# A change to a kernel

A Trainium2 kernel in Tile. Each change is traced through the code before it is run; then its result is given, and at the end why.

## The inputs

From the reference program:

~~~python
D_MODEL = 1024
BATCH = 1
SEQ = 256
DEPTH = 1
EPS = 1e-6
NEG = -1e30
SGU_WIDTH = 1024
SGU_GROUPS = 8
SGU_GROUP_DIM = SGU_WIDTH // SGU_GROUPS
CHUNK = 128
ATT_HEADS = 8
ATT_HEAD_DIM = 128
ATT_WIDTH = ATT_HEADS * ATT_HEAD_DIM
MOBA_BLOCK = 256
MOBA_TOPK = 3
Q_BLOCK = 64
NUM_BUCKETS = 32
MAX_DISTANCE = 128
IN_WIDTH = 2 * SGU_WIDTH + 3 * ATT_WIDTH
N_BRANCH = 2
MEM_LEN = 256
X_HEADS = 4
X_HEAD_DIM = 128
X_WIDTH = X_HEADS * X_HEAD_DIM
N_GROUPS = 8
EXPERTS_PER_GROUP = 8
N_EXPERTS = N_GROUPS * EXPERTS_PER_GROUP
TOP_K_EXPERTS = 2
EXPERT_HIDDEN = 512
MOE_BLOCK = 256
kernel_name = 'hybrid_sgu_moba_hmoe_block'
_drawn_inputs = setup_inputs
def setup_inputs(seed: int = 0) -> dict:
    key = jax.random.key(seed)
    ks = jax.random.split(key, 32)
    f32 = jnp.float32
    L = DEPTH
    D = D_MODEL
    def nrm(k, shape, scale):
        return jax.random.normal(k, shape, f32) * scale
    return {
        'x': nrm(ks[0], (BATCH, SEQ, D), 1.0),
        'mem': nrm(ks[1], (BATCH, MEM_LEN, D), 1.0),
        'norm_mix': 1.0 + nrm(ks[2], (L, D), 0.1),
        'w_in': nrm(ks[3], (L, D, IN_WIDTH), D ** -0.5),
        'w_gate': nrm(ks[4], (L, D, N_BRANCH * D), D ** -0.5),
        'b_gate': nrm(ks[5], (L, N_BRANCH * D), 0.1),
        'sgu_norm': 1.0 + nrm(ks[6], (L, SGU_WIDTH), 0.1),
        'w_spatial': nrm(ks[7], (L, SGU_GROUPS, CHUNK, CHUNK), CHUNK ** -0.5),
        'b_spatial': 1.0 + nrm(ks[8], (L, SGU_GROUPS, CHUNK), 0.1),
        'w_branch_a': nrm(ks[9], (L, SGU_WIDTH, D), SGU_WIDTH ** -0.5),
        'w_branch_b': nrm(ks[10], (L, ATT_WIDTH, D), ATT_WIDTH ** -0.5),
        'rel_bias': nrm(ks[11], (NUM_BUCKETS, ATT_HEADS), 0.3),
        'w_o': nrm(ks[12], (L, D, D), D ** -0.5),
        'norm_x': 1.0 + nrm(ks[13], (L, D), 0.1),
        'norm_mem': 1.0 + nrm(ks[14], (L, D), 0.1),
        'w_xq': nrm(ks[15], (L, D, X_WIDTH), D ** -0.5),
        'w_xkv': nrm(ks[16], (L, D, 2 * X_WIDTH), D ** -0.5),
        'w_xo': nrm(ks[17], (L, X_WIDTH, D), X_WIDTH ** -0.5),
        'norm_ffn': 1.0 + nrm(ks[18], (L, D), 0.1),
        'w_router_group': nrm(ks[19], (L, D, N_GROUPS), D ** -0.5),
        'b_router_group': nrm(ks[20], (L, N_GROUPS), 0.01),
        'w_router_expert': nrm(ks[21], (L, D, N_EXPERTS), D ** -0.5),
        'b_router_expert': nrm(ks[22], (L, N_EXPERTS), 0.01),
        'w_e_gate': nrm(ks[23], (L, N_EXPERTS, D, EXPERT_HIDDEN), D ** -0.5),
        'w_e_up': nrm(ks[24], (L, N_EXPERTS, D, EXPERT_HIDDEN), D ** -0.5),
        'w_e_down': nrm(ks[25], (L, N_EXPERTS, EXPERT_HIDDEN, D), EXPERT_HIDDEN ** -0.5),
        'norm_final': 1.0 + nrm(ks[26], (D,), 0.1),
    }
def setup_inputs(seed=0):
    import zlib
    import numpy as np
    out = dict(_drawn_inputs(seed))
    spreads = {}
    factors = {'norm_x': 3.729, 'b_router_group': 12.647, 'b_router_expert': 7.508}
    for name, (base, spread) in spreads.items():
        noise = np.random.default_rng([zlib.crc32(name.encode()), seed]).standard_normal(out[name].shape)
        drawn = base * np.exp(spread * noise) if base else spread * noise
        out[name] = jnp.asarray(drawn.astype(out[name].dtype))
    for name, factor in factors.items():
        out[name] = (out[name] * factor).astype(out[name].dtype)
    return out
~~~

## The kernel

This version passes the check below. Parts that the changes do not touch are left out, as marked.

~~~python
import math
from contextlib import ExitStack
import numpy as np
import concourse.bass as bass
import concourse.tile as tile
from concourse import mybir
from concourse.masks import make_identity
from concourse._compat import with_exitstack
F32 = mybir.dt.float32
F32R = mybir.dt.float32r
BF16 = mybir.dt.bfloat16
I32 = mybir.dt.int32
AF = mybir.ActivationFunctionType
ALU = mybir.AluOpType
AX = mybir.AxisListType
PSUM = bass.MemoryType.PSUM
DRAM = bass.MemoryType.DRAM
P = 128
D = 1024
T = 256
KC = D // P
EPS = 1e-6
NEG = -1e30
NE, NG, EPG = 64, 8, 8
EH = 512
SLOTS = 32
GE = 4
NGRP = NE // GE
HEADS, XHEADS = 8, 4
NBIG = 20
NBIG2 = 3
WARM0, WARM = 11, 16
CAPS = (9, 12, 14, 15, 13)
SPLIT_BUFS, SPLIT_K = 3, 4
MAGIC = float(0x5F3759DF)
PACKED = [("v", 4), ("u", 4), ("wa", 4), ("g", 8), ("k", 4), ("q", 4), ("va", 4), ("wb", 4), ("wo", 4),
          ("xk", 2), ("xq", 2), ("xv", 2), ("xo", 2)]
def _dense_index(name, i):
    base = 0
    for n, c in PACKED:
        if n == name:
            return base + i
        base += c
ORDER = [(n, i) for n, c in (("v", 4), ("u", 4), ("g", 8), ("va", 4)) for i in range(c)]
# ... lines 45 to 48 left out
def block_kernel(ctx, tc, x, xt, mem, memt, wp, par, wrp, brt, wsp, bsp, rel, oneh, gfin, weg, weu, wed, out):
    nc = tc.nc
    V, S, G, PE = nc.vector, nc.scalar, nc.gpsimd, nc.tensor
    const = ctx.enter_context(tc.tile_pool(name="const", bufs=1))
    big = ctx.enter_context(tc.tile_pool(name="big", bufs=NBIG))
    dram = ctx.enter_context(tc.tile_pool(name="dram", bufs=1, space=DRAM))
    live = {"w": 0, "a": 0, "x": 0}
    made = [0]
    extra = []
    def slot(name, shape=(P, 2048), dtype=F32, kind="a"):
        live[kind] += 1
        made[0] += 1
        assert live["w"] + live["a"] <= NBIG, (name, live)
        pool = extra[0] if kind == "x" else big
        return pool.tile(list(shape), dtype, tag="big", name=f"{name}_{made[0]}")
    def drop(n=1, kind="a"):
        live[kind] -= n
    pieces = [(wp[_dense_index(name, i)], (P, 2048)) for name, i in ORDER]
    def up_pieces(w, g, h):
        ws = w[g * GE:(g + 1) * GE].rearrange("e (p k) n -> p e k n", p=P)[:, :, 4 * h:4 * h + 4, :]
        if g == 0 and h == 0 and w is weg:
            return [(ws[:, :, k], (P, GE, EH)) for k in range(4)]
        return [(ws[:, e], (P, 4, EH)) for e in range(GE)]
    def down_pieces(g):
        ws = wed[g * GE:(g + 1) * GE].rearrange("e (j p) n -> p e j n", p=P)
        if g + 1 < NGRP:
            return [(ws[:, e, 2 * h:2 * h + 2], (P, 2, D)) for h in range(2) for e in range(GE)]
        halves = [(ws[:, e, 2 * h:2 * h + 2, n * 512:(n + 1) * 512], (P, 2, 512))
                  for n in range(2) for h in range(2 - n) for e in range(GE)]
        return halves + [(ws[:, e, j, 512:], (P, 512)) for j in (2, 3) for e in range(GE)]
    for g in range(NGRP):
        for h in range(2):
            pieces += up_pieces(weg, g, h) + up_pieces(weu, g, h)
        pieces += down_pieces(g)
    loaded = {}
    nxt, used, cap = [0], [0], [6]
    def pump():
        while nxt[0] < len(pieces):
            if extra and live["x"] < NBIG2:
                kind = "x"
            elif live["w"] < cap[0] and live["w"] + live["a"] < NBIG:
                kind = "w"
            else:
                break
            src, shape = pieces[nxt[0]]
            t = slot("w", shape, kind=kind)
            nc.sync.dma_start(t, src)
            loaded[nxt[0]] = (t, kind)
            nxt[0] += 1
    taken = []
    def take():
        i = used[0]
        used[0] += 1
        t, kind = loaded.pop(i)
        taken.append(kind)
        return t
    def done():
        while taken:
            live[taken.pop()] -= 1
        pump()
    h = const.tile([P, 2, D], F32, name="h")
    prm = const.tile([P, 56], F32, name="prm")
    nc.sync.dma_start(prm, par)
    g_mix, g_x, g_mem, g_sgu, g_ffn, b_gate = (
        prm[:, 0:8], prm[:, 8:16], prm[:, 16:24], prm[:, 24:32], prm[:, 32:40], prm[:, 40:56])
    xT = slot("xT", (P, KC, T))
    for c in range(4):
        if c % 2 == 0:
            loaded[c // 2] = (slot("w", kind="w"), "w")
        cs = slice(c % 2 * 1024, c % 2 * 1024 + 1024)
        nc.sync.dma_start(xT[:, 2 * c:2 * c + 2], xt[:, 2 * c:2 * c + 2])
        nc.sync.dma_start(loaded[c // 2][0][:, cs], pieces[c // 2][0][:, cs])
    nxt[0] = 2
    cap[0] = 3
    pump()
    nc.sync.dma_start(h, x.rearrange("(t p) d -> p t d", p=P))
    cap[0] = 6
    pump()
    ident = const.tile([P, P], F32, name="ident")
    make_identity(nc, ident)
    ss4, ss3 = const.tile([P, 2, 2], F32, name="ss4"), const.tile([P, 2], F32, name="ss3")
    lg = const.tile([P, 2, 72], F32, name="lg")
    brB = const.tile([P, 72], F32, name="brB")
    warm = const.tile([P, 1], F32, name="warm")
    S.activation(warm, ident[:, 0:1], AF.Gelu_apprx_tanh)
    def keep_warm(ps, n):
        for _ in range(n):
            PE.matmul(ps[:, :P], ident, ident, start=True, stop=True)
    def rsqrt_of(pool, ss, n, name, rest=None):
        w = ss.shape[1]
        m = pool.tile([P, w], F32, tag="rs_m", name="rs_m", bufs=2)
        m3 = pool.tile([P, w], F32, tag="rs_3", name="rs_3", bufs=2)
        t = pool.tile([P, w], F32, tag="rs_t", name="rs_t", bufs=2)
        u = pool.tile([P, w], F32, tag="rs_u", name="rs_u", bufs=2)
        y = pool.tile([P, w], F32, tag=name, name=name, bufs=1)
        if rest is None:
            V.tensor_scalar(m, ss, 1.0 / n, EPS, op0=ALU.mult, op1=ALU.add)
        else:
            V.scalar_tensor_tensor(m, ss, 1.0 / n, rest, op0=ALU.mult, op1=ALU.add)
        V.tensor_scalar(y.bitcast(I32), m.bitcast(I32), -0.5, MAGIC, op0=ALU.mult, op1=ALU.add)
        V.tensor_scalar(m3, m, -27.0 / 1024.0, None, op0=ALU.mult)
        def squared(by):
            for c in range(w):
                cs = slice(c, c + 1)
                V.scalar_tensor_tensor(t[:, cs], y[:, cs], y[:, cs], by[:, cs], op0=ALU.mult, op1=ALU.mult)
        squared(m)
        V.scalar_tensor_tensor(u, t, -10.0 / 3.0, t, op0=ALU.add, op1=ALU.mult)
        V.scalar_tensor_tensor(y, u, 5.0, y, op0=ALU.add, op1=ALU.mult)
        squared(m3)
        V.scalar_tensor_tensor(y, t, 0.5625, y, op0=ALU.add, op1=ALU.mult)
        return y
    with ExitStack() as ph:
        spl = ph.enter_context(tc.tile_pool(name="spl", bufs=SPLIT_BUFS))
        sm = ph.enter_context(tc.tile_pool(name="sm", bufs=2))
        acc = ph.enter_context(tc.tile_pool(name="acc", bufs=4, space=PSUM))
        tpp = ph.enter_context(tc.tile_pool(name="tpp", bufs=2, space=PSUM))
        atp = ph.enter_context(tc.tile_pool(name="atp", bufs=2, space=PSUM))
        def one(name, shape, dtype=F32):
            return sm.tile(list(shape), dtype, tag=name, name=name, bufs=1)
        newest = [None, None]
        def after_split():
            both = ExitStack()
            for ins in newest:
                both.enter_context(tc.issue_after(ins.ins))
            return both
        def split(src, shape):
            hi = spl.tile(shape, F32R, tag="hi", name="hi")
            lo = spl.tile(shape, F32R, tag="lo", name="lo")
            newest[0] = S.activation(hi, src, AF.Copy)
            newest[1] = V.tensor_sub(lo, src, hi.bitcast(F32))
            return hi, lo
        def parts(hi, lo, src, scale=None):
            if scale is None:
                a = S.activation(hi, src, AF.Copy)
                v = V.tensor_sub(lo, src, hi.bitcast(F32))
            else:
                a = S.activation(hi, src, AF.Copy, scale=scale)
                v = V.scalar_tensor_tensor(lo, src, scale, hi.bitcast(F32), op0=ALU.mult, op1=ALU.subtract)
            return a, v
        def to_features(xs, gam, hi, lo):
            for kp in range(KC // 2):
                tp = tpp.tile([P, 2, T], F32, tag="tp", name="tp")
                for j in range(2):
                    k = 2 * kp + j
                    for t in range(2):
                        PE.transpose(tp[:, j, t * P:(t + 1) * P], xs[:, t, k * P:(k + 1) * P], ident)
                for j in range(2):
                    k = 2 * kp + j
                    parts(hi[:, k], lo[:, k], tp[:, j], gam[:, k:k + 1])
        def mx_tile(name):
            return sm.tile([P, 2, T], F32, tag="mx", name=name, bufs=3)
        def squares(src, ss):
            junk = mx_tile("junk")
            S.activation(junk.rearrange("p a b -> p (a b)").bitcast(BF16), src, AF.Square, accum_out=ss)
        def row_of(r, name):
            rp = tpp.tile([P, T], F32, tag="tp", name="rp")
            for t in range(2):
                PE.matmul(rp[:, t * P:(t + 1) * P], r[:, t:t + 1].to_broadcast([P, P]), ident, start=True, stop=True)
            row = sm.tile([P, T], F32, tag="row", name=name, bufs=1)
            S.activation(row, rp, AF.Copy)
            return row[:, None, :].to_broadcast([P, 2, T])
        def feature_out(c, xh, xl, evac):
            w = take().rearrange("p (k n) -> p k n", k=KC)
            ps = acc.tile([P, 2, T], F32, tag="acc", name="acc")
            for m in range(2):
                for k0 in range(0, KC, 2 * SPLIT_K):
                    wh, wl = split(w[:, k0:k0 + 2 * SPLIT_K, m * P:(m + 1) * P], [P, 2 * SPLIT_K, P])
                    for k in range(k0, k0 + 2 * SPLIT_K):
                        PE.matmul(ps[:, m], wh[:, k - k0], xh[:, k], start=(k == 0), stop=False)
                        PE.matmul(ps[:, m], wh[:, k - k0], xl[:, k], start=False, stop=False)
                        PE.matmul(ps[:, m], wl[:, k - k0], xh[:, k], start=False, stop=(k == KC - 1))
            done()
            evac(c, ps)
        def token_out(c, kpieces, xh, xl, evac, before=None):
            ps = [acc.tile([P, 512], F32, tag="acc", name="acc") for _ in range(2)]
# ... lines 224 to 241 left out
        if WARM0:
            keep_warm(acc.tile([P, 512], F32, tag="acc", name="idle"), WARM0)
        xh, xl = slot("xh", (P, KC, T), F32R), slot("xl", (P, KC, T), F32R)
        rows = {}
        def x_parts(k0, k1):
            for k in range(k0, k1):
                rows["last"] = parts(xh[:, k], xl[:, k], xT[:, k], g_mix[:, k:k + 1])
# ... lines 249 to 254 left out
        G.affine_select(wspt, wspt, pattern=[[0, 8], [1, P]], compare_op=ALU.is_ge, fill=0.0, base=0,
                        channel_multiplier=-1)
        vg = slot("vg", (P, 2, D))
        ssv = one("ssv", [P, 2])
        def v_evac(c, t, ps):
            S.activation(vg[:, t, c * 512:(c + 1) * 512], ps, AF.Gelu_apprx_tanh, scale=rows["x"][:, t:t + 1])
        def input_rms():
            ssx = one("ssx", [P, 2])
            for t in range(2):
                squares(h[:, t], ssx[:, t:t + 1])
            rows["x"] = rsqrt_of(sm, ssx, D, "rx")
            rows["xB"] = row_of(rows["x"], "rxB")
# ... lines 267 to 270 left out
        def between(k):
            if k == 4:
                with after_split():
                    input_rms()
                    for t in range(2):
                        v_evac(0, t, ps0[t])
# ... lines 277 to 284 left out
        def u_evac(c, ps):
            t = mx_tile("ut")
            V.tensor_tensor(t, ps, rxB, op=ALU.mult)
            S.activation(uT[:, 2 * c:2 * c + 2], t, AF.Gelu_apprx_tanh)
# ... lines 289 to 291 left out
        oht = sm.tile([P, 384], F32, tag="s", name="oht", bufs=4)[:32]
        nc.sync.dma_start(relt, rel)
        nc.sync.dma_start(oht, oneh)
        bp = atp.tile([HEADS, 384], F32, tag="at", name="bp")
        PE.matmul(bp, relt, oht, start=True, stop=True)
        bs = sm.tile([P, 384], F32, tag="s", name="bs", bufs=4)[:HEADS]
        V.tensor_copy(bs[:, :256], bp[:, :256])
        V.memset(bs[:, 256:], NEG)
        brow = dram.tile([HEADS, 384], F32, name="brow")
        skew = dram.tile([HEADS, P, 384], F32, name="skew")
        bias = slot("bias", (P, HEADS, 256))
        nc.sync.dma_start(brow, bs)
        nc.sync.dma_start(skew, bass.AP(tensor=brow.tensor, offset=brow.offset, ap=[[384, HEADS], [0, P], [1, 384]]))
        nc.sync.dma_start(bias, bass.AP(tensor=skew.tensor, offset=skew.offset + 127,
                                        ap=[[383, P], [P * 384, HEADS], [1, 256]]))
        gates = [slot("g0", (P, KC, T)), slot("g1", (P, KC, T))]
        def gate_evac(c, ps):
            t = mx_tile("gt")
            V.tensor_tensor(t, ps, rxB, op=ALU.mult)
            for m in range(2):
                k = 2 * c + m
                S.activation(gates[k // 8][:, k % 8], t[:, m], AF.Sigmoid, bias=b_gate[:, k:k + 1])
        uh, ul = slot("uh", (P, KC, T), F32R), slot("ul", (P, KC, T), F32R)
        def sgu_mix(gp):
            mp = atp.tile([P, 2, T], F32, tag="at", name="mp")
# ... lines 317 to 333 left out
        def va_evac(c, t, ps):
            S.activation(va[:, t, c * 512:(c + 1) * 512], ps, AF.Copy, scale=rx[:, t:t + 1])
# ... lines 336 to 339 left out
        def k_evac(c, ps):
            V.tensor_tensor(kT[:, 2 * c:2 * c + 2], ps, rxB, op=ALU.mult)
        def q_evac(c, ps):
            V.tensor_tensor(qT[:, 2 * c:2 * c + 2], ps, rxB, op=ALU.mult)
# ... lines 344 to 346 left out
        def scores(hd):
            sp = atp.tile([P, 384], F32, tag="at", name="sp")
            PE.matmul(sp[:, :256], qT[:, hd, P:], kT[:, hd, :], start=True, stop=True)
            PE.matmul(sp[:, 256:], qT[:, hd, :P], kT[:, hd, :P], start=True, stop=True)
            s = sm.tile([P, 384], F32, tag="s", name="s", bufs=4)
            V.scalar_tensor_tensor(s[:, :256], sp[:, :256], sc, bias[:, hd], op0=ALU.mult, op1=ALU.add)
            V.scalar_tensor_tensor(s[:, 256:], sp[:, 256:], sc, bias[:, hd, P:], op0=ALU.mult, op1=ALU.add)
            nm = sm.tile([P, 2], F32, tag="nm", name="nm")
            V.tensor_reduce(nm[:, 0:1], s[:, :256], axis=AX.X, op=ALU.max, negate=True)
            V.tensor_reduce(nm[:, 1:2], s[:, 256:], axis=AX.X, op=ALU.max, negate=True)
            su = sm.tile([P, 2], F32, tag="su", name="su")
            S.activation(s[:, :256], s[:, :256], AF.Exp, bias=nm[:, 0:1], accum_out=su[:, 0:1])
            S.activation(s[:, 256:], s[:, 256:], AF.Exp, bias=nm[:, 1:2], accum_out=su[:, 1:2])
            ri = sm.tile([P, 2], F32, tag="ri", name="ri")
# ... lines 361 to 364 left out
        def mix_values(hd):
            s = probs.pop(hd)
            pt = tpp.tile([P, 384], F32, tag="tp", name="pt")
            PE.transpose(pt[:, :P], s[:, 256:], ident)
            PE.transpose(pt[:, P:256], s[:, :P], ident)
            PE.transpose(pt[:, 256:], s[:, P:256], ident)
            pT = sm.tile([P, 384], F32, tag="s", name="pT", bufs=4)
            S.activation(pT, pt, AF.Copy)
            op = atp.tile([P, T], F32, tag="at", name="op")
            PE.matmul(op, va[:, 0, hd * P:(hd + 1) * P], pT[:, :256], start=True, stop=False)
            PE.matmul(op[:, P:], va[:, 1, hd * P:(hd + 1) * P], pT[:, 256:], start=False, stop=True)
            parts(ah[:, hd], al[:, hd], op)
        def ya_evac(c, ps):
            cs = slice(2 * c, 2 * c + 2)
            V.tensor_mul(gates[0][:, cs], gates[0][:, cs], ps)
# ... lines 380 to 401 left out
        def merge(c, ps):
            cs = slice(2 * c, 2 * c + 2)
            t = mx_tile("mt")
            V.tensor_mul(t, ps, gates[1][:, cs])
            V.tensor_add(t, t, gates[0][:, cs])
            parts(mh[:, cs], ml[:, cs], t)
# ... lines 408 to 410 left out
        def add_h(c, t, ps):
            V.tensor_add(h[:, t, c * 512:(c + 1) * 512], h[:, t, c * 512:(c + 1) * 512], ps)
# ... lines 413 to 429 left out
        def kx_evac(c, ps):
            V.tensor_tensor(kxT[:, 2 * c:2 * c + 2], ps, rmB, op=ALU.mult)
# ... lines 432 to 441 left out
        V.tensor_scalar(rys, ry, sc, None, op0=ALU.mult)
        qx = slot("qx")[:, :1024].rearrange("p (h t) -> p h t", h=XHEADS)
        wr = []
        for n in range(2):
            half = sm.tile([P, 384], F32, tag="s", name="wr", bufs=4)[:, :4 * 72].rearrange("p (k n) -> p k n", k=4)
# ... lines 447 to 450 left out
        def xscores(hd):
            sp = atp.tile([P, 2, T], F32, tag="at", name="xsp")
            for t in range(2):
                PE.matmul(sp[:, t], qx[:, hd, t * P:(t + 1) * P], kxT[:, hd], start=True, stop=True)
            nm = sm.tile([P, 2], F32, tag="nm", name="xnm")
# ... lines 456 to 458 left out
            su = sm.tile([P, 2], F32, tag="su", name="xsu")
# ... lines 460 to 462 left out
            ri = sm.tile([P, 2], F32, tag="ri", name="xri")
# ... lines 464 to 476 left out
        for hd in range(XHEADS):
            pr = probs.pop(hd)
            pt = tpp.tile([P, 2, T], F32, tag="tp", name="xpt")
# ... lines 480 to 484 left out
            op = atp.tile([P, T], F32, tag="at", name="xop")
# ... lines 486 to 489 left out
        lps = [atp.tile([P, 72], F32, tag="at", name="lp") for _ in range(2)]
        def h3_squares(n):
            for t in range(2):
                junk = acc.tile([P, 512], F32, tag="acc", name="junk3")
                S.activation(junk, h[:, t, n * 512:(n + 1) * 512], AF.Square, accum_out=ss4[:, t, n:n + 1])
        def turn(kp):
            tp = tpp.tile([P, 2, T], F32, tag="tp", name="tp3")
            turned[kp] = mx_tile("x3T")
            for j in range(2):
                k = 2 * kp + j
                for t in range(2):
                    PE.transpose(tp[:, j, t * P:(t + 1) * P], h[:, t, k * P:(k + 1) * P], ident)
                if j == 0:
                    V.tensor_scalar(turned[kp][:, j], tp[:, j], g_ffn[:, k:k + 1], None, op0=ALU.mult)
                else:
                    S.activation(turned[kp][:, j], tp[:, j], AF.Copy, scale=g_ffn[:, k:k + 1])
        turned = {}
        def logits(kp):
            for j in range(2):
                k = 2 * kp + j
                for t in range(2):
                    mm = PE.matmul(lps[t], turned[kp][:, j, t * P:(t + 1) * P], wr[k],
                                   start=(k == 0), stop=(k == KC - 1))
            return mm
        def between(k):
            if k:
                turn(0)
                turn(1)
                h3_squares(0)
                V.tensor_scalar(ss3, ss4[:, :, 0], 1.0 / D, EPS, op0=ALU.mult, op1=ALU.add)
# ... lines 520 to 529 left out
        mm = logits(3)
        for t in range(2):
            V.scalar_tensor_tensor(lg[:, t], lps[t], r3[:, t:t + 1], brB, op0=ALU.mult, op1=ALU.add)
        if WARM:
            with tc.issue_after(mm.ins):
                keep_warm(acc.tile([P, 512], F32, tag="acc", name="idle"), WARM)
    extra.append(ctx.enter_context(tc.tile_pool(name="big2", bufs=NBIG2)))
    mo = ctx.enter_context(tc.tile_pool(name="mo", bufs=1))
    ps_g = ctx.enter_context(tc.tile_pool(name="ps_g", bufs=1, space=PSUM))
    ps_u = ctx.enter_context(tc.tile_pool(name="ps_u", bufs=1, space=PSUM))
    ps_a = ctx.enter_context(tc.tile_pool(name="ps_a", bufs=1, space=PSUM))
    ps_t = ctx.enter_context(tc.tile_pool(name="ps_t", bufs=2, space=PSUM))
    def mt(name, shape, dtype=F32, bufs=1):
        return mo.tile(list(shape), dtype, tag=name, name=name, bufs=bufs)
    pump()
    iom = mt("iom", [P, 2, 8])
    G.iota(iom, pattern=[[0, 2], [-1, 8]], base=8, channel_multiplier=0, allow_small_or_imprecise_dtypes=True)
    low = mt("low", [P, 8, 8])
    G.memset(low, 1.0)
    G.affine_select(low, low, pattern=[[1, 8], [-1, 8]], compare_op=ALU.is_gt, fill=0.0, base=0, channel_multiplier=0)
    ios = mt("ios", [P, SLOTS])
    G.iota(ios, pattern=[[1, SLOTS]], base=1, channel_multiplier=0, allow_small_or_imprecise_dtypes=True)
    io128 = mt("io128", [P, P])
    G.iota(io128, pattern=[[1, P]], base=1, channel_multiplier=0, allow_small_or_imprecise_dtypes=True)
    io64 = mt("io64", [P, NE])
    G.iota(io64, pattern=[[-1, NE]], base=NE, channel_multiplier=0, allow_small_or_imprecise_dtypes=True)
    tri = mt("tri", [P, 2, P], BF16)
    G.memset(tri, 1.0)
# ... lines 558 to 560 left out
    def bc8(a):
        return a.to_broadcast([P, 2, 8])
    gm = mt("gm", [P, 2, 1])
    V.tensor_reduce(gm, gl, axis=AX.X, op=ALU.max)
    gc = mt("gc", [P, 2, 8])
    V.tensor_tensor(gc, gl, bc8(gm), op=ALU.is_ge)
    V.tensor_mul(gc, gc, iom)
    gb = mt("gb", [P, 2, 1])
    V.tensor_reduce(gb, gc, axis=AX.X, op=ALU.max)
    og = mt("og", [P, 2, 8])
    V.tensor_tensor(og, gc, bc8(gb), op=ALU.is_equal)
# ... lines 572 to 575 left out
    V.tensor_tensor(ev, el.rearrange("p t (g j) -> p t g j", g=8), og[:, :, :, None].to_broadcast(sq8), op=ALU.mult)
    V.tensor_reduce(es, ev.rearrange("p t g j -> p t j g"), axis=AX.X, op=ALU.add)
    mine, other = es[:, :, :, None].to_broadcast(sq8), es[:, :, None, :].to_broadcast(sq8)
    V.tensor_tensor(ev, other, mine, op=ALU.is_equal)
    V.tensor_tensor(ev2[:, :, :, 1], other, mine, op=ALU.is_gt)
    V.tensor_tensor(ev, ev, low[:, None, :, :].to_broadcast(sq8), op=ALU.mult)
    V.tensor_reduce(ahead, ev2.rearrange("p t j a i -> p t j (a i)"), axis=AX.X, op=ALU.add)
    wt = mt("wt", [P, 2, NE])
    ab = mt("ab", [P, 2, NE], BF16)
# ... lines 585 to 587 left out
    rp = ps_u.tile([P, 3, NE], F32, tag="u", name="rp")
    PE.matmul(rp[:, 0], tri[:, 1], ab[:, 0], start=True, stop=True)
    PE.matmul(rp[:, 1], tri[:, 0], ab[:, 0], start=True, stop=False)
    PE.matmul(rp[:, 1], tri[:, 1], ab[:, 1], start=False, stop=True)
    PE.matmul(rp[:, 2], tri[:, 0], ab[:, 0], start=True, stop=False)
    PE.matmul(rp[:, 2], tri[:, 0], ab[:, 1], start=False, stop=True)
    rk = mt("rk", [P, 2, NE])
    def pick(g):
        gt = mt("gt", [P, 2, P])
        for t in range(2):
            x = rk[:, t, g * GE:(g + 1) * GE]
            V.tensor_tensor(gt[:, t].rearrange("p (e s) -> p e s", e=GE), x[:, :, None].to_broadcast([P, GE, SLOTS]),
                            ios[:, None, :].to_broadcast([P, GE, SLOTS]), op=ALU.is_equal)
        return gt
    for es_ in (slice(0, GE), slice(GE, NE)):
        V.scalar_tensor_tensor(rk[:, :, es_], rp[:, 0:2, es_], 1.0, ab[:, :, es_], op0=ALU.add, op1=ALU.mult)
        if es_.start == 0:
            gt = pick(0)
    g3b = g_ffn[:, :, None].to_broadcast([P, KC, P])
    def gather_chunks(xg, gt, k0, size):
        ks = slice(k0, k0 + size)
        xp = ps_t.tile([P, size, P], F32, tag="t", name="xp")
        for k in range(size):
            for t in range(2):
                PE.matmul(xp[:, k], h[:, t, (k0 + k) * P:(k0 + k + 1) * P], gt[:, t], start=(t == 0), stop=(t == 1))
        V.tensor_tensor(xg[:, ks], xp, g3b[:, ks], op=ALU.mult)
    def gather(gt):
        xg = mt("xg", [P, KC, P])
        for k0 in (0, 4):
            gather_chunks(xg, gt, k0, 4)
        return xg
    def by_slot(gt, gw):
        cp = ps_t.tile([P, T + 1], F32, tag="t", name="cp")
        for t in range(2):
            PE.transpose(cp[:, t * P:(t + 1) * P], gw[:, t], ident)
        for t in range(2):
            PE.matmul(cp[:, T:], gt[:, t], r3[:, t:t + 1], start=(t == 0), stop=(t == 1))
        cw = mt("cw", [P, T + 1], bufs=2)
        S.activation(cw, cp, AF.Copy)
        return cw
    def weigh(g, gt):
        gw = mt("gw", [P, 2, P])
        for t in range(2):
            w = wt[:, t, g * GE:(g + 1) * GE]
            G.tensor_tensor(gw[:, t].rearrange("p (e s) -> p e s", e=GE),
                            gt[:, t].rearrange("p (e s) -> p e s", e=GE),
                            w[:, :, None].to_broadcast([P, GE, SLOTS]), op=ALU.mult)
        return by_slot(gt, gw)
    silu = [None]
    def hidden(ws, pg, pu, cw):
        sg, hd, hT = ws[:, 0:512], ws[:, 512:1024], ws[:, 1024:1536].rearrange("p (j n) -> p j n", j=4)
        silu[0] = S.activation(sg, pg, AF.Silu, scale=cw[:, T:])
        V.scalar_tensor_tensor(hd, pu, cw[:, T:], sg, op0=ALU.mult, op1=ALU.mult)
        hp = ps_t.tile([P, 4, P], F32, tag="t", name="hp")
        for j in range(4):
            PE.transpose(hp[:, j], hd[:, j * P:(j + 1) * P], ident)
        S.activation(hT, hp, AF.Copy)
        return hT
    y_acc = [[ps_a.tile([P, 512], F32, tag=f"a{t}{n}", name=f"a{t}{n}") for n in range(2)] for t in range(2)]
    def combine(ws, py, cw, n, first=False, last=True):
        ns = slice(n * 512, (n + 1) * 512)
        S.activation(ws[:, ns], py[n], AF.Copy)
        for t in range(2):
            mm = PE.matmul(y_acc[t][n], cw[:, t * P:(t + 1) * P], ws[:, ns], start=first, stop=last)
        return mm
    xg = mt("xg", [P, KC, P])
    for k0 in (0, 2):
        gather_chunks(xg, gt, k0, 2)
    ge = mt("ge", [P, 2, 8])
    gz = mt("gz", [P, 2, 1])
    V.tensor_tensor(ge, gl, bc8(gm), op=ALU.subtract)
    S.activation(ge, ge, AF.Exp)
    V.tensor_reduce(gz, ge, axis=AX.X, op=ALU.add)
    m1, t8 = mt("m1", [P, 2, 1]), mt("t8", [P, 2, 8])
    V.tensor_reduce(m1, es, axis=AX.X, op=ALU.max)
    V.tensor_tensor(t8, es, bc8(m1), op=ALU.subtract)
    S.activation(t8, t8, AF.Exp)
    V.scalar_tensor_tensor(t8, ahead, 1.5, t8, op0=ALU.is_lt, op1=ALU.mult)
    w1 = mt("w1", [P, 2, 1])
    V.tensor_reduce(w1, t8, axis=AX.X, op=ALU.add)
    V.tensor_mul(w1, w1, gz)
    V.reciprocal(w1, w1)
    V.tensor_mul(t8, t8, bc8(w1))
    V.tensor_tensor(wt.rearrange("p t (g j) -> p t g j", g=8), og[:, :, :, None].to_broadcast(sq8),
                    t8[:, :, None, :].to_broadcast(sq8), op=ALU.mult)
    jobs = mt("jobs", [P, NE])
    job2 = mt("job2", [P, NE])
    V.tensor_scalar(jobs, rp[:, 2], float(SLOTS), None, op0=ALU.is_gt)
    V.tensor_scalar(job2, rp[:, 2], float(SLOTS + P), None, op0=ALU.is_gt)
    V.tensor_add(jobs, jobs, job2)
    njf = mt("njf", [P, 1])
    V.tensor_reduce(njf, jobs, axis=AX.X, op=ALU.add)
    nji = mt("nji", [P, 1], I32)
    V.tensor_copy(nji, njf)
    ssf = mt("ssf", [P, 2, 2])
    sf, root = mt("sf", [P, 2]), mt("root", [P, 2])
    eps = mt("eps", [P, 1])
    eps_root = mt("eps_root", [P, 1])
    G.memset(eps, EPS)
    def finish(t, n):
        ns = slice(n * 512, (n + 1) * 512)
        hp = h[:, t].rearrange("q (k p) -> q p k", k=KC)[:, n * 64:(n + 1) * 64, :]
        V.tensor_tensor(hn[:, t, ns].rearrange("q (p k) -> q p k", k=KC), hp,
                        y_acc[t][n].rearrange("q (p k) -> q p k", k=KC), op=ALU.add)
        if t == 0:
            S.activation(fo[:, t, ns], hn[:, t, ns], AF.Square, accum_out=ssf[:, t, n:n + 1])
        else:
            V.scalar_tensor_tensor(fo[:, t, ns], hn[:, t, ns], 1.0, hn[:, t, ns], op0=ALU.mult, op1=ALU.mult,
                                   accum_out=ssf[:, t, n:n + 1])
        G.tensor_mul(hg[:, t, ns], hn[:, t, ns], gf[:, ns])
    def finish_root():
        V.tensor_add(sf, ssf[:, :, 0], ssf[:, :, 1])
        S.activation(root, sf, AF.Sqrt, scale=1.0 / D, bias=eps)
    gps = []
    for g in range(NGRP):
        final = g + 1 == NGRP
        cap[0] = NBIG - (1 if g + 4 < NGRP else 5)
        if g + 4 == NGRP:
            gfr = slot("gf")
        if g + 3 == NGRP:
            nc.sync.dma_start(gfr[0:1, D:], gfin)
        if g + 2 == NGRP:
            gf = gfr[:, :D]
            V.memset(gf[0:1, :P], 1.0)
            for n in range(2):
                gp = ps_t.tile([P, 512], F32, tag="t", name="gp")
                PE.matmul(gp, gf[0:1, :P], gfr[0:1, D + n * 512:D + (n + 1) * 512], start=True, stop=True)
                gps.append(gp)
            for n in range(2):
                S.activation(gf[:, n * 512:(n + 1) * 512], gps[n], AF.Copy)
        pg = ps_g.tile([P, EH], F32, tag="g", name="pg")
        pu = ps_u.tile([P, EH], F32, tag="u", name="pu")
        for hh in range(2):
            for po_ in (pg, pu):
                by_chunk = g == 0 and hh == 0 and po_ is pg
                wg = [] if by_chunk else [take() for _ in range(GE)]
                for k in range(4):
                    if by_chunk:
                        wk = take()
                    for e in range(GE):
                        es_ = slice(SLOTS * e, SLOTS * (e + 1))
                        PE.matmul(po_[es_], xg[:, 4 * hh + k, es_], wk[:, e] if by_chunk else wg[e][:, k],
                                  start=(hh == 0 and k == 0), stop=(hh == 1 and k == 3))
                    if by_chunk:
                        done()
                        if k in (1, 3):
                            gather_chunks(xg, gt, k + 3, 2)
                if not by_chunk:
                    done()
        if g == 0:
            cw = weigh(0, gt)
        ws = slot("ws")
        hT = hidden(ws, pg, pu, cw)
        cw_now = cw
        if not final:
            gt = pick(g + 1)
            xg, cw = gather(gt), weigh(g + 1, gt)
        else:
            fo, hg, hn = slot("fo", (P, 2, D)), slot("hg", (P, 2, D)), slot("hn", (P, 2, D))
        py = [ps_t.tile([P, 512], F32, tag="t", name="py") for _ in range(2)]
        def down(j, n, wd):
            for e in range(GE):
                es_ = slice(SLOTS * e, SLOTS * (e + 1))
                PE.matmul(py[n][es_], hT[:, j, es_], wd[e], start=(j == 0), stop=(j == 3))
        if not final:
            for hh in range(2):
                wd = [take() for _ in range(GE)]
                for j in range(2):
                    for n in range(2):
                        down(2 * hh + j, n, [w[:, j, n * 512:(n + 1) * 512] for w in wd])
                done()
            for n in range(2):
                combine(ws, py, cw_now, n, g == 0, False)
        else:
            for hh in range(2):
                wd = [take() for _ in range(GE)]
                for j in range(2):
                    down(2 * hh + j, 0, [w[:, j] for w in wd])
                done()
            mm = combine(ws, py, cw_now, 0)
            for t in range(2):
                finish(t, 0)
            with tc.issue_after(silu[0].ins):
                S.activation(eps_root, eps, AF.Sqrt)
            with tc.issue_after(mm.ins):
                wd = [take() for _ in range(GE)]
                for j in range(2):
                    down(j, 1, [w[:, j] for w in wd])
                done()
                for j in range(2, 4):
                    down(j, 1, [take() for _ in range(GE)])
                done()
                combine(ws, py, cw_now, 1)
                for t in range(2):
                    finish(t, 1)
            finish_root()
        drop()
        pump()
    nj = nc.values_load(nji[0:1, 0:1], min_val=0, max_val=16)
    with tc.If(nj > 0):
        with tc.For_i(0, nj, 1):
            e64 = mt("ev2", [P, 2, 8, 2, 8]).rearrange("p a b c d -> p (a b c d)")
            c64, o64, t64 = (e64[:, i * NE:(i + 1) * NE] for i in range(3))
            V.tensor_scalar(c64, jobs, 0.0, None, op0=ALU.is_gt)
            V.tensor_mul(c64, c64, io64)
            b64 = mt("b64", [P, 1])
            V.tensor_reduce(b64, c64, axis=AX.X, op=ALU.max)
            V.tensor_scalar(o64, c64, b64, None, op0=ALU.is_equal)
            base = mt("base", [P, 1])
            V.tensor_mul(t64, o64, jobs)
            V.tensor_reduce(base, t64, axis=AX.X, op=ALU.add)
            V.tensor_scalar(base, base, float(P), float(SLOTS - P), op0=ALU.mult, op1=ALU.add)
            V.tensor_sub(jobs, jobs, o64)
            eif, eii = mt("eif", [P, 1]), mt("eii", [P, 1], I32)
            V.tensor_scalar(eif, b64, -1.0, float(NE), op0=ALU.mult, op1=ALU.add)
            V.tensor_copy(eii, eif)
            ei = nc.values_load(eii[0:1, 0:1], engines=(mybir.EngineType.SP,), min_val=0, max_val=NE - 1)
            gt, gw = mt("gt", [P, 2, P]), mt("gw", [P, 2, P])
            re_, we_ = mt("re", [P, 2]), mt("we", [P, 2])
            for t in range(2):
                V.tensor_mul(t64, rk[:, t], o64)
                V.tensor_reduce(re_[:, t:t + 1], t64, axis=AX.X, op=ALU.add)
                V.tensor_sub(re_[:, t:t + 1], re_[:, t:t + 1], base)
                V.tensor_mul(t64, wt[:, t], o64)
                V.tensor_reduce(we_[:, t:t + 1], t64, axis=AX.X, op=ALU.add)
                V.tensor_scalar(gt[:, t], io128, re_[:, t:t + 1], None, op0=ALU.is_equal)
                V.tensor_scalar(gw[:, t], io128, re_[:, t:t + 1], we_[:, t:t + 1], op0=ALU.is_equal, op1=ALU.mult)
            xg, cw = gather(gt), by_slot(gt, gw)
            pg = ps_g.tile([P, EH], F32, tag="g", name="pgo")
            pu = ps_u.tile([P, EH], F32, tag="u", name="puo")
            for hh in range(2):
                for po_, w in ((pg, weg), (pu, weu)):
                    wo = big.tile([P, 4, EH], F32, tag="big", name="wo")
                    nc.sync.dma_start(
                        wo, w[bass.ds(ei, 1)].rearrange("o (p k) n -> p (o k) n", p=P)[:, 4 * hh:4 * hh + 4, :])
                    for k in range(4):
                        PE.matmul(po_, xg[:, 4 * hh + k], wo[:, k], start=(hh == 0 and k == 0),
                                  stop=(hh == 1 and k == 3))
            ws = big.tile([P, 2048], F32, tag="big", name="wso")
            hT = hidden(ws, pg, pu, cw)
            py = [ps_t.tile([P, 512], F32, tag="t", name="pyo") for _ in range(2)]
            for hh in range(2):
                wo = big.tile([P, 2, D], F32, tag="big", name="wdo")
                nc.sync.dma_start(
                    wo, wed[bass.ds(ei, 1)].rearrange("o (j p) n -> p (o j) n", p=P)[:, 2 * hh:2 * hh + 2, :])
                for j in range(2):
                    for n in range(2):
                        PE.matmul(py[n], hT[:, 2 * hh + j], wo[:, j, n * 512:(n + 1) * 512],
                                  start=(hh == 0 and j == 0), stop=(hh == 1 and j == 1))
            for n in range(2):
                combine(ws, py, cw, n)
        for t in range(2):
            for n in range(2):
                finish(t, n)
        finish_root()
    rf, sq = mt("rf", [P, 2]), mt("sq", [P, 2])
    V.tensor_scalar(sf, sf, -0.5 / D, -0.5 * EPS, op0=ALU.mult, op1=ALU.add)
    V.reciprocal(rf, root)
    for t in range(2):
        ts = slice(t, t + 1)
        V.scalar_tensor_tensor(sq[:, ts], rf[:, ts], rf[:, ts], sf[:, ts], op0=ALU.mult, op1=ALU.mult)
    for t in range(2):
        ts = slice(t, t + 1)
        V.scalar_tensor_tensor(rf[:, ts], sq[:, ts], 1.5, rf[:, ts], op0=ALU.add, op1=ALU.mult)
    ov = out.rearrange("(t p) d -> p t d", p=P)
    for n in range(2):
        ns = slice(n * 512, (n + 1) * 512)
        V.tensor_scalar(fo[:, 0, ns], hg[:, 0, ns], rf[:, 0:1], None, op0=ALU.mult)
        S.activation(fo[:, 1, ns], hg[:, 1, ns], AF.Copy, scale=rf[:, 1:2])
        nc.sync.dma_start(ov[:, 0, ns], fo[:, 0, ns])
        nc.scalar.dma_start(ov[:, 1, ns], fo[:, 1, ns])
def _by_feature(w):
    return w.reshape(8, P, -1, 256).transpose(2, 1, 0, 3).reshape(-1, P, 2048)
def _by_token(w):
    return w.reshape(w.shape[0] // 512, 4, P, -1, 512).transpose(3, 0, 2, 1, 4).reshape(-1, P, 2048)
def _rows_down(a):
    return a.T.reshape(8, P, T).transpose(1, 0, 2)
def _distance_buckets():
    dist = 255 - np.arange(384)
    n = np.maximum(dist, 0)
    nf = np.maximum(n, 1).astype(np.float32)
    large = 16 + (np.log(nf / np.float32(16)) / np.float32(math.log(128 / 16)) * np.float32(16)).astype(np.int32)
    bucket = np.where(n < 16, n, np.minimum(large, 31))
    return ((np.arange(32)[:, None] == bucket) & (dist >= 0)).astype(np.float32)
def _arrays(x, mem, norm_mix, w_in, w_gate, b_gate, sgu_norm, w_spatial, b_spatial, w_branch_a, w_branch_b,
            rel_bias, w_o, norm_x, norm_mem, w_xq, w_xkv, w_xo, norm_ffn, w_router_group, b_router_group,
# ... lines 874 to 886 left out
    wr = wr[perm].reshape(8, P, 72).transpose(1, 0, 2)
    return {
        "x": x[0][:, perm], "xt": _rows_down(x[0]), "mem": mem[0], "memt": _rows_down(mem[0]), "wp": np.concatenate(dense), "par": par, "wrp": wr,
        "brt": np.concatenate([b_router_group[0], b_router_expert[0]])[None],
# ... lines 891 to 894 left out
def kernel(**inputs):
    import concourse.bacc as _bacc
    from concourse.bass_utils import run_bass_kernel_spmd as _run
    nc = _bacc.Bacc("TRN2", target_bir_lowering=False, num_devices=1)
    arrays, args = {}, []
    for name, a in _arrays(**{k: np.asarray(v) for k, v in inputs.items()}).items():
        a = np.ascontiguousarray(a)
        arrays[f"in_{name}"] = a
        args.append(nc.dram_tensor(f"in_{name}", a.shape, mybir.dt.from_np(a.dtype), kind="ExternalInput").ap())
    args.append(nc.dram_tensor("out_0", (T, D), F32, kind="ExternalOutput").ap())
    with tile.TileContext(nc) as tc:
        block_kernel(tc, *args)
    r = _run(nc, [arrays], core_ids=[0])
    return r.results[0]["out_0"].reshape(1, T, D)
~~~

## The check

Each version is built for the chip and then run in the instruction-level simulator with its race detector on. The run must end, and the outputs must be finite and agree with the reference within bounds. A version can fail by a data race, a semaphore race, a deadlock, NaN or inf, wrong values, a read of memory that it has not written, or a refusal by the build. The simulator fills memory that was never written with NaN and refuses most reads of bytes that still belong to an earlier tile. Tile gives a tile its slot at its first write; tiles of one tag take their slots in the order in which the code first writes them, while other ready work may be reordered; a deadlock over slots is found when the kernel is built.

## Change 1, to the kernel above

~~~diff
--- before.py
+++ after.py
@@ -32,6 +32,8 @@
 WARM0, WARM = 11, 16
 CAPS = (9, 12, 14, 15, 13)
 SPLIT_BUFS, SPLIT_K = 3, 4
+BLOCKS = [(0, 512), (512, 768), (768, 1024)]
+WARM_END = 3
 MAGIC = float(0x5F3759DF)
 PACKED = [("v", 4), ("u", 4), ("wa", 4), ("g", 8), ("k", 4), ("q", 4), ("va", 4), ("wb", 4), ("wo", 4),
           ("xk", 2), ("xq", 2), ("xv", 2), ("xo", 2)]
@@ -71,11 +73,8 @@
         return [(ws[:, e], (P, 4, EH)) for e in range(GE)]
     def down_pieces(g):
         ws = wed[g * GE:(g + 1) * GE].rearrange("e (j p) n -> p e j n", p=P)
-        if g + 1 < NGRP:
-            return [(ws[:, e, 2 * h:2 * h + 2], (P, 2, D)) for h in range(2) for e in range(GE)]
-        halves = [(ws[:, e, 2 * h:2 * h + 2, n * 512:(n + 1) * 512], (P, 2, 512))
-                  for n in range(2) for h in range(2 - n) for e in range(GE)]
-        return halves + [(ws[:, e, j, 512:], (P, 512)) for j in (2, 3) for e in range(GE)]
+        return [(ws[:, e, 2 * h:2 * h + 2, lo:hi], (P, 2, hi - lo))
+                for lo, hi in (BLOCKS if g + 1 == NGRP else [(0, D)]) for h in range(2) for e in range(GE)]
     for g in range(NGRP):
         for h in range(2):
             pieces += up_pieces(weg, g, h) + up_pieces(weu, g, h)
@@ -644,12 +643,12 @@
         S.activation(hT, hp, AF.Copy)
         return hT
     y_acc = [[ps_a.tile([P, 512], F32, tag=f"a{t}{n}", name=f"a{t}{n}") for n in range(2)] for t in range(2)]
-    def combine(ws, py, cw, n, first=False, last=True):
-        ns = slice(n * 512, (n + 1) * 512)
-        S.activation(ws[:, ns], py[n], AF.Copy)
-        for t in range(2):
-            mm = PE.matmul(y_acc[t][n], cw[:, t * P:(t + 1) * P], ws[:, ns], start=first, stop=last)
-        return mm
+    def sums(t, lo, hi):
+        return y_acc[t][lo // 512][:, lo % 512:lo % 512 + hi - lo]
+    def combine(ws, py, dst, cw, lo, hi, first=False, last=False):
+        S.activation(ws[:, lo:hi], py, AF.Copy)
+        for t in range(2):
+            PE.matmul(dst[t], cw[:, t * P:(t + 1) * P], ws[:, lo:hi], start=first, stop=last)
     xg = mt("xg", [P, KC, P])
     for k0 in (0, 2):
         gather_chunks(xg, gt, k0, 2)
@@ -679,25 +678,34 @@
     V.tensor_reduce(njf, jobs, axis=AX.X, op=ALU.add)
     nji = mt("nji", [P, 1], I32)
     V.tensor_copy(nji, njf)
-    ssf = mt("ssf", [P, 2, 2])
-    sf, root = mt("sf", [P, 2]), mt("root", [P, 2])
-    eps = mt("eps", [P, 1])
-    eps_root = mt("eps_root", [P, 1])
+    ssf = mt("ssf", [P, 2, len(BLOCKS)])
+    mean, half = mt("mean", [P, 2]), mt("half", [P, 2])
+    eps, root = mt("eps", [P, 1]), mt("root", [P, 2])
+    rf, sq = mt("rf", [P, 2]), mt("sq", [P, 2])
     G.memset(eps, EPS)
-    def finish(t, n):
-        ns = slice(n * 512, (n + 1) * 512)
-        hp = h[:, t].rearrange("q (k p) -> q p k", k=KC)[:, n * 64:(n + 1) * 64, :]
-        V.tensor_tensor(hn[:, t, ns].rearrange("q (p k) -> q p k", k=KC), hp,
-                        y_acc[t][n].rearrange("q (p k) -> q p k", k=KC), op=ALU.add)
-        if t == 0:
-            S.activation(fo[:, t, ns], hn[:, t, ns], AF.Square, accum_out=ssf[:, t, n:n + 1])
+    ov = out.rearrange("(t p) d -> p t d", p=P)
+    def squares_of(t, b, src):
+        lo, hi = BLOCKS[b]
+        S.activation(hn[:, t, lo:hi], src, AF.Square, accum_out=ssf[:, t, b:b + 1])
+        ts = slice(t, t + 1)
+        if b + 1 < len(BLOCKS):
+            V.tensor_scalar(mean[:, ts], ssf[:, t, b:b + 1], 1.0 / D, mean[:, ts] if b else EPS, op0=ALU.mult, op1=ALU.add)
         else:
-            V.scalar_tensor_tensor(fo[:, t, ns], hn[:, t, ns], 1.0, hn[:, t, ns], op0=ALU.mult, op1=ALU.mult,
-                                   accum_out=ssf[:, t, n:n + 1])
-        G.tensor_mul(hg[:, t, ns], hn[:, t, ns], gf[:, ns])
-    def finish_root():
-        V.tensor_add(sf, ssf[:, :, 0], ssf[:, :, 1])
-        S.activation(root, sf, AF.Sqrt, scale=1.0 / D, bias=eps)
+            S.activation(root[:, ts], ssf[:, t, b:b + 1], AF.Sqrt, scale=1.0 / D, bias=mean[:, ts])
+            V.scalar_tensor_tensor(half[:, ts], ssf[:, t, b:b + 1], 1.0 / D, mean[:, ts], op0=ALU.mult, op1=ALU.add)
+            V.tensor_scalar(half[:, ts], half[:, ts], -0.5, None, op0=ALU.mult)
+    def weighted(t, b, src):
+        lo, hi = BLOCKS[b]
+        V.tensor_mul(hg[:, t, lo:hi], src, gf[:, lo:hi])
+    def norm(t):
+        ts = slice(t, t + 1)
+        V.reciprocal(rf[:, ts], root[:, ts])
+        V.scalar_tensor_tensor(sq[:, ts], rf[:, ts], rf[:, ts], half[:, ts], op0=ALU.mult, op1=ALU.mult)
+        V.scalar_tensor_tensor(rf[:, ts], sq[:, ts], 1.5, rf[:, ts], op0=ALU.add, op1=ALU.mult)
+        S.activation(fo[:, t, :512], hg[:, t, :512], AF.Copy, scale=rf[:, ts])
+        V.tensor_scalar(fo[:, t, 512:], hg[:, t, 512:], rf[:, ts], None, op0=ALU.mult)
+        nc.scalar.dma_start(ov[:, t, :512], fo[:, t, :512])
+        nc.sync.dma_start(ov[:, t, 512:], fo[:, t, 512:])
     gps = []
     for g in range(NGRP):
         final = g + 1 == NGRP
@@ -744,47 +752,73 @@
             xg, cw = gather(gt), weigh(g + 1, gt)
         else:
             fo, hg, hn = slot("fo", (P, 2, D)), slot("hg", (P, 2, D)), slot("hn", (P, 2, D))
-        py = [ps_t.tile([P, 512], F32, tag="t", name="py") for _ in range(2)]
-        def down(j, n, wd):
-            for e in range(GE):
-                es_ = slice(SLOTS * e, SLOTS * (e + 1))
-                PE.matmul(py[n][es_], hT[:, j, es_], wd[e], start=(j == 0), stop=(j == 3))
+        def down(j, py, e, wd):
+            es_ = slice(SLOTS * e, SLOTS * (e + 1))
+            return PE.matmul(py[es_], hT[:, j, es_], wd, start=(j == 0), stop=(j == 3))
         if not final:
+            py = [ps_t.tile([P, 512], F32, tag="t", name="py") for _ in range(2)]
             for hh in range(2):
                 wd = [take() for _ in range(GE)]
                 for j in range(2):
                     for n in range(2):
-                        down(2 * hh + j, n, [w[:, j, n * 512:(n + 1) * 512] for w in wd])
+                        for e in range(GE):
+                            down(2 * hh + j, py[n], e, wd[e][:, j, n * 512:(n + 1) * 512])
                 done()
             for n in range(2):
-                combine(ws, py, cw_now, n, g == 0, False)
+                combine(ws, py[n], [y_acc[t][n] for t in range(2)], cw_now, n * 512, (n + 1) * 512, g == 0)
+            if g == 0:
+                for t in range(2):
+                    for n in range(2):
+                        hv = h[:, t].rearrange("q (k p) -> q p k", k=KC)[:, n * 64:(n + 1) * 64, :]
+                        PE.matmul(y_acc[t][n].rearrange("q (p k) -> q p k", k=KC), ident, hv, start=False, stop=False)
         else:
-            for hh in range(2):
-                wd = [take() for _ in range(GE)]
-                for j in range(2):
-                    down(2 * hh + j, 0, [w[:, j] for w in wd])
-                done()
-            mm = combine(ws, py, cw_now, 0)
-            for t in range(2):
-                finish(t, 0)
             with tc.issue_after(silu[0].ins):
-                S.activation(eps_root, eps, AF.Sqrt)
-            with tc.issue_after(mm.ins):
-                wd = [take() for _ in range(GE)]
-                for j in range(2):
-                    down(j, 1, [w[:, j] for w in wd])
-                done()
-                for j in range(2, 4):
-                    down(j, 1, [take() for _ in range(GE)])
-                done()
-                combine(ws, py, cw_now, 1)
+                S.activation(rf[:, 0:1], eps, AF.Sqrt)
+            totals = []
+            for b, (lo, hi) in enumerate(BLOCKS):
+                at_end = b + 1 == len(BLOCKS)
+                py = ps_t.tile([P, hi - lo], F32, tag="t", name="py")
+                dst = [sums(t, lo, hi) for t in range(2)]
+                if at_end:
+                    for t in range(2):
+                        V.tensor_copy(hn[:, t, lo:hi], dst[t])
+                    dst = [p.tile([P, hi - lo], F32, tag=n, name=f"end{t}") for t, (p, n) in
+                           enumerate(((ps_g, "g"), (ps_u, "u")))]
+                    for t in range(2):
+                        PE.matmul(dst[t], ident, hn[:, t, lo:hi], start=True, stop=False)
+                for hh in range(2):
+                    if at_end and hh:
+                        for e in range(GE):
+                            wd = take()
+                            for j in range(2):
+                                mm = down(2 + j, py, e, wd[:, j])
+                            if e + 1 < GE:
+                                with tc.issue_after(mm.ins):
+                                    keep_warm(idle, WARM_END)
+                    else:
+                        wd = [take() for _ in range(GE)]
+                        for j in range(2):
+                            for e in range(GE):
+                                mm = down(2 * hh + j, py, e, wd[e][:, j])
+                        if at_end:
+                            idle = ps_t.tile([P, P], F32, tag="t", name="idle")
+                            with tc.issue_after(mm.ins):
+                                keep_warm(idle, WARM_END)
+                    done()
+                combine(ws, py, dst, cw_now, lo, hi, last=True)
+                totals.append(dst)
                 for t in range(2):
-                    finish(t, 1)
-            finish_root()
+                    squares_of(t, b, dst[t])
+                    weighted(t, b, dst[t])
+                    if at_end:
+                        norm(t)
         drop()
         pump()
     nj = nc.values_load(nji[0:1, 0:1], min_val=0, max_val=16)
     with tc.If(nj > 0):
+        for t in range(2):
+            for b, (lo, hi) in enumerate(BLOCKS):
+                V.tensor_copy(hn[:, t, lo:hi], totals[b][t])
         with tc.For_i(0, nj, 1):
             e64 = mt("ev2", [P, 2, 8, 2, 8]).rearrange("p a b c d -> p (a b c d)")
             c64, o64, t64 = (e64[:, i * NE:(i + 1) * NE] for i in range(3))
@@ -835,27 +869,18 @@
                         PE.matmul(py[n], hT[:, 2 * hh + j], wo[:, j, n * 512:(n + 1) * 512],
                                   start=(hh == 0 and j == 0), stop=(hh == 1 and j == 1))
             for n in range(2):
-                combine(ws, py, cw, n)
-        for t in range(2):
-            for n in range(2):
-                finish(t, n)
-        finish_root()
-    rf, sq = mt("rf", [P, 2]), mt("sq", [P, 2])
-    V.tensor_scalar(sf, sf, -0.5 / D, -0.5 * EPS, op0=ALU.mult, op1=ALU.add)
-    V.reciprocal(rf, root)
-    for t in range(2):
-        ts = slice(t, t + 1)
-        V.scalar_tensor_tensor(sq[:, ts], rf[:, ts], rf[:, ts], sf[:, ts], op0=ALU.mult, op1=ALU.mult)
-    for t in range(2):
-        ts = slice(t, t + 1)
-        V.scalar_tensor_tensor(rf[:, ts], sq[:, ts], 1.5, rf[:, ts], op0=ALU.add, op1=ALU.mult)
-    ov = out.rearrange("(t p) d -> p t d", p=P)
-    for n in range(2):
-        ns = slice(n * 512, (n + 1) * 512)
-        V.tensor_scalar(fo[:, 0, ns], hg[:, 0, ns], rf[:, 0:1], None, op0=ALU.mult)
-        S.activation(fo[:, 1, ns], hg[:, 1, ns], AF.Copy, scale=rf[:, 1:2])
-        nc.sync.dma_start(ov[:, 0, ns], fo[:, 0, ns])
-        nc.scalar.dma_start(ov[:, 1, ns], fo[:, 1, ns])
+                ns = slice(n * 512, (n + 1) * 512)
+                S.activation(ws[:, ns], py[n], AF.Copy)
+                for t in range(2):
+                    pt = ps_t.tile([P, 512], F32, tag="t", name="pt")
+                    PE.matmul(pt, cw[:, t * P:(t + 1) * P], ws[:, ns], start=True, stop=True)
+                    V.tensor_add(hn[:, t, ns], hn[:, t, ns], pt)
+        for t in range(2):
+            for b, (lo, hi) in enumerate(BLOCKS):
+                weighted(t, b, hn[:, t, lo:hi])
+                squares_of(t, b, hn[:, t, lo:hi])
+        for t in range(2):
+            norm(t)
 def _by_feature(w):
     return w.reshape(8, P, -1, 256).transpose(2, 1, 0, 3).reshape(-1, P, 2048)
 def _by_token(w):
~~~

### Trace

1. Hunks, in order.
- Constants: `BLOCKS` (widths 512, 256, 256) and `WARM_END = 3`.
- `down_pieces`: the last group gives 3×2×4 = 24 pieces, shaped (P,2,512) and (P,2,256), tags `big`.
- `sums`, `combine`: column views of `y_acc`; the destination becomes an argument.
- `ssf` becomes [P,2,3]; new `mean`, `half`; `squares_of`, `weighted`, `norm` replace `finish`; the output DMAs move into `norm`.
- Group loop: `h` enters `y_acc` by identity matmul at g = 0; the last group runs three blocks; new PSUM tiles `end0` (tag `g`), `end1` (tag `u`), `idle` (tag `t`); the `If` begins with copies of `totals` into `hn`.
- Overflow loop: adds into `hn` through `pt` (tag `t`); `norm` runs again inside the `If`; the old tail goes.

2. Do pieces and takes agree? The list order is block, h, e. The loop takes 4 for each (b, hh): 8 per block, 24 in all. Block 0 uses `wd[e][:, j]` of width 512 against `py` [P,512]; blocks 1 and 2 use width 256 against [P,256]. At most 4 pieces are held before `done()`. With `cap[0]` = 15 and the five tiles `gf`, `ws`, `fo`, `hg`, `hn`, the total is 20 = `NBIG`. The counts match.

3. Is the residual added correctly? At g = 0, `combine(..., g == 0)` writes all 512 columns of each `y_acc[t][n]` with `start=True`, one bank per tile. The Trainium skill, PSUM — Partial Sum Buffer, states that a matmul without the first flag adds where the written-bit is set. The identity matmul with `start=False` follows on the same engine and adds `hv`. The view `[:, n * 64:(n + 1) * 64, :]` is that of the removed `finish`: 64×8 = 512 moving columns, with a contiguous output. No printed line of the expert phase writes `h`. The sum equals the old `hp + y_acc`.

4. The three blocks. `sums(t,0,512)` is `y_acc[t][0]`; `sums(t,512,768)` is `y_acc[t][1][:, 0:256]`; `sums(t,768,1024)` is `y_acc[t][1][:, 256:512]`. No `start=True` touches these banks after g = 0, so blocks 0 and 1 accumulate. For b = 2, `V.tensor_copy(hn[:, t, lo:hi], dst[t])` reads a partial sum, which the same page allows when synchronised. The identity matmul seeds `end{t}` with `start=True`, and `combine` adds on top. `squares_of` overwrites `hn[:, t, 768:1024]` only after the matmul read, a dependency on tile `hn` that Tile orders. The ScalarE square and the VectorE `tensor_mul` read one bank of one tile, and Tile serialises such a pair. `tensor_mul` has one PSUM input and writes `hg` in SBUF, both legal.

5. Tag `t`, two slots, last group. First writes come in the order `hp`, `py`(b0), `py`(b1), `py`(b2), `idle`. Each `py` is freed by the copy in `combine`. `idle` needs the slot of `py`(b1), whose copy does not depend on `idle`. `py`(b2) and `idle` are live together: two tiles, two banks, so the `start=True` of `keep_warm` clears no bit of `py`. `idle` is bound at hh = 0 before its use at hh = 1. In the overflow loop, taken in code order, `py[0]` is freed by its copy, `pt`(t=0) takes that slot, its `tensor_add` frees it for `pt`(t=1), and then `py[1]` is copied. No cycle forms on this tag. The banks total 1 + 1 + 4 + 2 = 8.

6. The norm arithmetic. b = 0 writes `mean` = ssf0/D + EPS; b = 1 adds ssf1/D; b = 2 gives `root` = sqrt(ssf2/D + mean) and `half` = −0.5·(ssf2/D + mean). That is the old `sf` expression. `rf[:, 0:1]` from the table-loading Sqrt is overwritten by `V.reciprocal` before any read. `hg[:, t]` is complete after `weighted(t, 2, ...)`, which precedes `norm(t)`. Inside the `If`, `weighted` reads `hn` before the in-place Square, and b = 0 restarts `mean`. Every new name has a writer ahead of its reader.

7. Are the two writes of `out` ordered when nj > 0? The first `nc.scalar.dma_start` reads `fo[:, t, :512]`. The second `S.activation(fo[:, t, :512], ...)` must follow that DMA's completion, and the second DMA follows the activation. The `nc.sync` half has the same chain through `V.tensor_scalar`. The tile `fo` closes it.

8. Tags `g` and `u`, one slot each. Before the `If`, `end0` takes the slot of the last `pg`, freed after the Silu, and `end1` that of `pu`, freed after the `hd` product. Neither depends on `end{t}`. Then `totals[2]` holds `end0` and `end1`, and `V.tensor_copy(hn[:, t, lo:hi], totals[b][t])` reads them inside `with tc.If(nj > 0)`. In the same `If`, `pg = ps_g.tile(..., tag="g", name="pgo")` and `puo` on tag `u` need those same single slots. Can the slots be handed over?
- A tile's release depends on all its accessors. For `end0` these are the matmuls and readers outside the `If` and the copy inside it.
- The `If` is scheduled as one unit, with nothing from outside interleaved in it.
- `end0` is made and written outside, and must also be released when the branch is skipped. A release that serves both paths comes after the unit.
- The first write of `pgo` lies inside the unit, so it needs a slot that is freed only once the unit ends, and the unit cannot end without it.

In the passing version every tag reallocated inside the `If` (`g`, `u`, `t`, `gt`, `gw`, `xg`, `ev2`) had its earlier tile last touched before the `If`; `y_acc`, `jobs` and `rk` crossed the boundary on tags never reallocated. This change is the first to need a handover inside. No printed line says where Tile places such a release. If it sits directly after the copy, the slot frees and the step closes. No printed line frees it explicitly.

9. Lines of `_arrays`, `token_out` and the router are left out; the diff does not touch them.

10. Weighing. Steps 2 to 7 close on printed lines: counts, written-bits, tag `t`, arithmetic and the double output write. The one open fault is step 8, the read of `end0` and `end1` inside the `If` against `pgo` and `puo` on one-slot tags. It does not depend on the data or on nj, since slots are assigned when the kernel is built, so it would be met before any instruction runs. The forecast is a deadlock over slots `g` and `u` found at build, with a pass as the alternative if the release can be placed inside the branch.

Verdict before the run: it deadlocks (chance of passing: 36 in 100).

### Result

The version deadlocked.

~~~text
DeadlockException: Deadlock detected!
Tile pgo_6816 (needed by I-6733, BassTileLoopBlock from kernel.py::822) is waiting for a slot of tag 'g' of pool 'ps_g' (bufs=1); all of that tag's slots are held by end0_6652.
If the tiles on a line above must be live at the same time, raise bufs= for their tag or give some of them another tag.
  line 930, in kernel: with tile.TileContext(nc) as tc:
~~~

## Trying a fix

Step 8 found this: the loop block's `pgo_6816` waits for the single slot of tag `g`, held by `end0_6652`, which the branch's copy reads. `puo` against `end1` is the same slip. Both overflow accumulators need other slots; tag `t` has two, free by then.

~~~diff
--- before.py
+++ after.py
@@ -848,6 +848,6 @@
                 V.tensor_scalar(gw[:, t], io128, re_[:, t:t + 1], we_[:, t:t + 1], op0=ALU.is_equal, op1=ALU.mult)
             xg, cw = gather(gt), by_slot(gt, gw)
-            pg = ps_g.tile([P, EH], F32, tag="g", name="pgo")
-            pu = ps_u.tile([P, EH], F32, tag="u", name="puo")
+            pg = ps_t.tile([P, EH], F32, tag="t", name="pgo")
+            pu = ps_t.tile([P, EH], F32, tag="t", name="puo")
             for hh in range(2):
                 for po_, w in ((pg, weg), (pu, weu)):
~~~

`end0` and `end1` may now keep their slots through the branch. On tag `t`, `xp` and `cp` are read out before `pgo` and `puo` fill both slots; the Silu frees one for `hp`, and the `hd` product frees the other. No wait runs backwards, and PSUM stays at eight banks. The remaining risk is a fault that the build had not yet reached, such as the partial-sum read; that weighs less than the closed handover. Chance of passing: 82 in 100.

The patched version passed the check.

The run confirms that the patched version passes the check, though it was not run on a chip; it does not show whether the overflow branch was taken. The patch cures the fault for the check and keeps the branch-only copies. On tag `t`, `pgo` now waits for the slot of a gather tile and `puo` for that of `cp`. Copying the last block's `dst[t]` into `hn` after its square and before the `If` is another place to mend.

## Why change 1 failed

A tile's release depends on all its accessors, as step 8 sets out. A one-slot tag allocated inside a `tc.If` therefore needs the last reader of an earlier tile made and written outside to come before the branch. In the original kernel the last `pg` was last read by the Silu and the last `pu` by the `hd` product, both before the `If`.

On a chip. The build stops while the instructions are being ordered, so no program exists and nothing reaches a chip.

The trace in hindsight. Step 8 decided it, and its open doubt, whether the release could sit directly after the copy, is settled: the slot was still held when the loop needed it. That step rested on an inference about the placement of the release, and it kept a pass as the alternative. Its second pair, `end1` against `puo`, is not named by the message; the patched version moves both accumulators in one hunk, so no run tested that pair alone. One sentence of step 8 is too wide: its list of tags reallocated inside the `If` omits `cw` and `big`, and on `big` the earlier tiles `gf`, `fo`, `hg` and `hn` were touched inside the `If` of the passing version, where `wo` and `wso` take other slots of the 20. This does not touch the forecast. The first build stopped before steps 2 to 7 could be run; the patched version ran with the lines they discuss before the branch unchanged and passed.

To carry over. When a change puts a read of a tile made outside into a `tc.If` body, check whether that body also allocates a tile on the same tag with no spare slot; here a tile made outside and last read inside the branch kept its only slot when the loop in the branch needed it.
